# A change to a kernel

A Trainium2 kernel in raw Bass. Each change is traced through the code before it is run; then its result is given, and at the end why.

## The inputs

From the reference program:

~~~python
D_MODEL = 1024
BATCH = 1
SEQ = 512
DEPTH = 1
CONV_DIM = 512
CONV_WIDTH = 3
N_HEADS = 16
N_KV_HEADS = 4
HEAD_DIM = 64
GROUP = N_HEADS // N_KV_HEADS
CMP_LEN = 32
CMP_STRIDE = 16
CMP_HIDDEN = 256
SEL_LEN = 64
SEL_TOP = 16
WINDOW = 512
Q_BLOCK = 64
N_NSA_BRANCHES = 3
D_FF = -(-8 * D_MODEL // (3 * 256)) * 256
EPS = 1e-6
Q_COLS = N_HEADS * HEAD_DIM
KV_COLS = N_KV_HEADS * HEAD_DIM
IN_SIZES = (CONV_DIM, CONV_DIM, CONV_DIM, Q_COLS,
            KV_COLS, KV_COLS, KV_COLS, KV_COLS, KV_COLS, KV_COLS,
            N_NSA_BRANCHES * N_HEADS, D_MODEL, D_MODEL)
IN_COLS = sum(IN_SIZES)
N_MEM = 256
MLA_HEADS = 4
QK_NOPE = 128
QK_ROPE = 64
QK_HEAD = QK_NOPE + QK_ROPE
V_HEAD = 128
Q_LORA = 384
KV_LORA = 256
ROPE_THETA = 10000.0
Q_BLOCK_2 = 128
HG_HEADS = 4
HG_DK = 128
HG_DV = 128
HG_CHUNK = 64
MEM_HEADS = 4
MEM_HEAD_DIM = 128
MLA_WIDTH = MLA_HEADS * V_HEAD
HG_KWIDTH = HG_HEADS * HG_DK
HG_WIDTH = HG_HEADS * HG_DV
MEM_WIDTH = MEM_HEADS * MEM_HEAD_DIM
def setup_inputs(seed=0):
    out = dict(first_inputs(seed))
    for name, value in second_inputs(seed + 1).items():
        if name != "x":
            out[name + "_2"] = value
    return out
def setup_inputs(seed=0):
    import zlib
    import numpy as np
    out = dict(_drawn_inputs(seed))
    spreads = {}
    factors = {'cmp_pos_k': 8.0,
     'q_a_norm_2': 2.721,
     'mla_q_norm_2': 2.776,
     'mla_k_norm_2': 2.769,
     'hg_lb_logits_2': 8.0,
     'hg_out_norm_2': 3.986,
     'mem_q_norm_2': 3.381,
     'mla_out_norm_2': 3.414,
     'mem_out_norm_2': 3.598,
     'norm_ffn_2': 4.468}
    for name, (base, spread) in spreads.items():
        noise = np.random.default_rng([zlib.crc32(name.encode()), seed]).standard_normal(out[name].shape)
        drawn = base * np.exp(spread * noise) if base else spread * noise
        out[name] = __import__('jax').numpy.asarray(drawn.astype(out[name].dtype))
    for name, factor in factors.items():
        out[name] = (out[name] * factor).astype(out[name].dtype)
    return out
~~~

## The kernel

This version passes the check below. Parts that the changes do not touch are left out, as marked.

~~~python
from contextlib import ExitStack
import numpy as np
import concourse.bass as bass
from concourse import mybir
F32 = mybir.dt.float32
F32R = mybir.dt.float32r
I32 = mybir.dt.int32
ALU = mybir.AluOpType
ACT = mybir.ActivationFunctionType
AX = mybir.AxisListType
P = 128
D = 1024
S = 512
TT = S // P
# ... lines 15 to 17 left out
NH, NKV, HD = 16, 4, 64
GROUP = NH // NKV
CMP_LEN, CMP_STRIDE, CMP_HID = 32, 16, 256
NCMP = (S - CMP_LEN) // CMP_STRIDE + 1
# ... lines 22 to 25 left out
NEG = -1e30
FLOOR = -1e29
NMEM = 256
QLORA, KVLORA, ROPE, NOPE, VH = 384, 256, 64, 128, 128
QKH = NOPE + ROPE
# ... lines 31 to 43 left out
CONST_COLS = {}
# ... lines 45 to 47 left out
    CONST_COLS[_name] = (_at, _at + _n)
    _at += _n
NCONST = _at
# ... lines 51 to 59 left out
def shape_constants():
# ... lines 61 to 70 left out
    end = np.arange(NCMP)[None, None, :] * CMP_STRIDE + CMP_LEN - 1
# ... lines 72 to 74 left out
    half = ROPE // 2
# ... lines 76 to 93 left out
        self.sem, self.n = sem, 0
# ... lines 95 to 101 left out
    def __init__(self, name, blocks, panels, chunks, groups, freed_by, cols, rows=P, natural=False,
                 tokens=S, banks=None):
        self.name, self.blocks, self.panels, self.chunks, self.groups = name, blocks, panels, chunks, groups
        self.freed_by, self.cols, self.rows, self.natural, self.tokens = freed_by, cols, rows, natural, tokens
        self.tiles = len(freed_by)
# ... lines 107 to 112 left out
        for n, (panel, tile, _) in enumerate(groups):
# ... lines 114 to 154 left out
def plan(jobs, signals, splits, before, split):
    ends, loads, panel, group = [], [0, 0], 0, 0
    tenant = {}
    for job in jobs:
        if job.name in before:
            for name, n in before[job.name]:
                split[name] = signals["val"].reserve(n)
        if job.name in splits:
            job.split0 = signals["val"].reserve(splits[job.name])
        job.panel0, job.group0, job.load0 = panel, group, list(loads)
        job.free0 = {f: job.split0 if f == "val" else signals[f].n for f in set(job.freed_by)}
        job.tenant0 = {b: tenant.get(b) for b in job.banks}
# ... lines 167 to 178 left out
def freed(job, tile, block):
    f = job.freed_by[tile]
    each = job.freed_by.count(f)
    return job.free0[f] + each * block + job.freed_by[:tile].count(f) + 1
def tile_done(job, tile, block):
    return job.group0 + len(job.groups) * block + job.last_group[tile]
def build(nc, A, out):
# ... lines 186 to 192 left out
    consts = at("consts", [P, NCONST], F32, 48)
# ... lines 194 to 196 left out
    XN, AR, TAIL = 74, 106, 202
# ... lines 198 to 224 left out
    k_cmp = at("k_cmp", [P, NKV * NCMP], F32, XN + 22.25)
    v_cmp = at("v_cmp", [P, NKV, HD], F32, XN + 23)
    hid_cmp = [at(f"hid_cmp{n}", [P, 2, NKV * NCMP], F32, XN + 24 + n) for n in range(2)]
    pT = [[at(f"pT{n}_{b}", [P, S], F32, AR + 72.75 + 8 * n + 2 * b) for b in range(4 - n)] for n in range(2)]
    o_pair = at("o_pair", [P, TT, 2, HD], F32, AR + 86.75)
    o_w = at("o_w", [P, 8, HD], F32, AR + 88.75)
    q_s = at("q_s", [P, S], F32, AR + 90.75)
# ... lines 232 to 294 left out
    with ctx:
        ps = [ctx.enter_context(nc.psum_tensor(f"bank{n}", [P, 512], F32)) for n in range(8)]
# ... lines 297 to 299 left out
        w_hi_done, w_lo_done, gemm_done = sem("w_hi_done"), sem("w_lo_done"), sem("gemm_done")
        signals = {f: Signal(sem(f"{f}_freed")) for f in ("act", "dve")}
# ... lines 302 to 311 left out
        blk_hi_ready, blk_lo_ready = sem("blk_hi_ready"), sem("blk_lo_ready")
        cmp_done, cmp_ready = sem("cmp_done"), sem("cmp_ready")
        q_staged, scores_done, scores_taken, negm_ready, exp_done = (
            sem(n) for n in ("q_staged", "scores_done", "scores_taken", "negm_ready", "exp_done"))
        pT_done, pT_act, pT_dve, pv_done, o_taken, o_part, pair_done = (
            sem(n) for n in ("pT_done", "pT_act", "pT_dve", "pv_done", "o_taken", "o_part", "pair_done"))
# ... lines 318 to 332 left out
        pool_waited, dve_waited = sem("pool_waited"), sem("dve_waited")
        jobs = {}
        for job in make_jobs():
# ... lines 336 to 352 left out
        def mask_of(w):
            a, b = CONST_COLS["causal"]
            return consts[:, b - w:b]
# ... lines 356 to 358 left out
        def panel_view(slot, job, tensors=raw):
# ... lines 360 to 408 left out
        def in2(first, n=512):
# ... lines 410 to 452 left out
        operand_ready = {
# ... lines 454 to 458 left out
            "attn_out": split_wait(SPLIT["o"]), "w_o": split_wait(jobs["attn_out"].split0),
            "up": split_wait(SPLIT["norm_ffn"]), "down": split_wait(jobs["up"].split0),
        }
        def over_blocks(eng, job, body, ahead=0):
# ... lines 463 to 469 left out
        def loads_until(job, i, hh):
            slot = (job.panel0 + hh) % 2 if job.looped else (job.panel0 + job.panels * i + hh) % 2
            if job.looped:
                before = i * (job.panels // 2) + len([x for x in range(hh) if (hh - x) % 2 == 0]) + 1
            else:
                n = job.panels * i + hh
                before = len([x for x in range(n + 1) if (n - x) % 2 == 0])
            return slot, job.load0[slot] + job.loads * before
        def end_before(job, i, hh):
# ... lines 479 to 484 left out
            return job.group0 + g * (i - 1) + job.end_of_panel[hh - 2 + job.panels]
        def sp_job(sp, name):
            job = jobs[name]
            def block(i):
                for hh in range(job.panels):
                    p = job.panel0 + job.panels * i + hh
                    slot = loads_until(job, 0 if job.looped else i, hh)[0]
                    if not isinstance(p, int) or p >= 2:
                        sp.wait_ge(w_lo_done, p - 1)
                    for dst, src in load_of[name](panel_view(slot, job), i, hh):
                        sp.dma_start(dst, src).then_inc(raw_loaded[slot], 16)
            over_blocks(sp, job, block)
        def pool_job(pool, name):
            job = jobs[name]
            def block(i):
                for hh in range(job.panels):
                    p = job.panel0 + job.panels * i + hh
                    slot, n = loads_until(job, i, hh)
                    pool.wait_ge(raw_loaded[slot], n * 16)
                    e = end_before(job, i, hh)
                    if e is not None:
                        pool.wait_ge(gemm_done, e)
                    if not isinstance(i, int):
                        pool.sem_inc(pool_waited, 1)
                    src = raw[slot][:, 0:job.used]
                    hi, lo = w_hi[slot][:, 0:job.used], w_lo[slot][:, 0:job.used]
                    pool.tensor_scalar(hi, src, 1.0, 1.0, ALU.mult, ALU.mult).then_inc(w_hi_done, 1)
                    pool.wait_ge(w_hi_done, p + 1)
                    pool.tensor_tensor(lo, src, hi.bitcast(F32), ALU.subtract).then_inc(w_lo_done, 1)
            over_blocks(pool, job, block)
        def pe_job(pe, name, between=()):
            job = jobs[name]
# ... lines 517 to 523 stand in the diff
                        opened.add(panel)
                        pe.wait_ge(w_lo_done, p + 1)
                    bank = ps[job.banks[tile]]
                    first = tile not in started
                    if first:
                        started.add(tile)
                        if not isinstance(i, int) or i > 0:
                            pe.wait_ge(signals[job.freed_by[tile]].sem, freed(job, tile, i - 1))
                        elif job.tenant0[job.banks[tile]]:
                            f, n = job.tenant0[job.banks[tile]]
                            pe.wait_ge(signals[f].sem, n)
                    last_of_tile = (panel, tile) == [(a, b) for a, b, _ in job.groups if b == tile][-1]
                    hi, lo = panel_view(slot, job, w_hi), panel_view(slot, job, w_lo)
                    for n, (k, K) in enumerate(ks):
                        if K not in seen:
                            seen.add(K)
# ... lines 540 to 546 stand in the diff
                            pe.matmul(o, a, hi[:, k, :], start=begin, stop=False)
                            pe.matmul(o, a, lo[:, k, :], start=False, stop=False)
                            mm = pe.matmul(o, b, hi[:, k, :], start=False, stop=end)
                        else:
                            o = bank[:, 0:job.tokens]
                            a = hi[:, k, P * tile:P * tile + P] if job.cols > P else hi[:, k, :]
                            b = lo[:, k, P * tile:P * tile + P] if job.cols > P else lo[:, k, :]
# ... lines 554 to 561 stand in the diff
            act.wait_ge(val_ready, n + 1)
            act.activation(dst, val[slot][:, 0:dst.shape[-1]] if src is None else src, ACT.Copy).then_inc(hi_ready, 1)
        def val_free(dve, n):
            if not isinstance(n, int) or n >= 2:
                dve.wait_ge(lo_ready, n - 1)
        def dve_lo(dve, n, dst, hi, src=None, slot=None):
            dve.wait_ge(hi_ready, n + 1)
            dve.tensor_tensor(dst, val[slot][:, 0:dst.shape[-1]] if src is None else src, hi.bitcast(F32),
                              ALU.subtract).then_inc(lo_ready, 1)
        norms = {}
        def add_norm(name, src, dst, gain_name, chunks, split0, ready, tokens=S, width=None):
# ... lines 573 to 576 left out
        add_norm("ffn", h, (xn_hi, xn_lo), "g_ffn", KC, SPLIT["norm_ffn"],
                 lambda c: (signals["dve"].sem, freed(jobs["w_o"], c % 4, c // 4)))
        add_norm("final", h, (h, None), "g_final", KC, None,
                 lambda c: (signals["dve"].sem, freed(jobs["down"], c % 2, c // 2)))
# ... lines 581 to 583 left out
        add_norm("cq", cq, (cq_hi, cq_lo), "q_a", 3, SPLIT["cq"],
                 lambda c: (signals["act"].sem, freed(jobs["lat_a"], c, 0)))
        add_norm("ckv", ckv, (ckv_hi, ckv_lo), "kv_a", 2, SPLIT["ckv"],
                 lambda c: (signals["act"].sem, freed(jobs["lat_b"], 0, 0)))
# ... lines 588 to 590 left out
        for n in range(H2):
            k_ = mem_k[:, n, :]
            add_parts(f"mem_k{n}", [(k_, k_, gain("mem_k"), k_)], P, NMEM,
                      lambda c: (signals["act"].sem, freed(jobs["mem_k"], 3, 0)))
        for n in range(H2):
            q_ = mq[:, n, :]
            add_parts(f"mem_q{n}", [(q_, q_, gain("mem_q"), q_)], P, S,
                      lambda c: (signals["act"].sem, freed(jobs["mq"], 3, 0)))
        for n in range(H2):
            r_ = slice(ROPE * (n % 2), ROPE * (n % 2) + ROPE)
            q_, qr_, k_, kr_ = qn[:, n, :], qr[r_, n // 2, :], kn[:, n, :], krh[r_, n // 2, :]
            add_parts(f"q{n}", [(q_, q_, gain("mla_q"), q_), (qr_, qr_, gain("mla_q", 1)[r_, :], qr_)], QKH, S,
                      lambda c: (signals["act"].sem, freed(jobs["uq_rope"], 1, 0)))
            add_parts(f"k{n}", [(k_, k_, gain("mla_k"), k_), (kr[0:ROPE, :], krb[r_, :], None, kr_)], QKH, S,
                      lambda c: (signals["act"].sem, freed(jobs["ukv_k"], 3, 0)))
        add_norm("ffn_2", h, (xn_hi, xn_lo), "norm_ffn", KC, SPLIT["norm_ffn_2"],
                 lambda c: (signals["dve"].sem, freed(jobs["w_out"], c % 4, c // 4)))
        def parts_of(m):
            N = m["tokens"]
# ... lines 610 to 613 left out
        def act_norm(act, name):
            m = norms[name]
            N = m["tokens"]
            for c, (src, *_) in enumerate(parts_of(m)):
# ... lines 618 to 622 left out
                rows = src.shape[0]
                act.activation(sq[k % 2][0:rows, 0:N], src, ACT.Square).then_inc(sq_ready, 1)
            act.wait_ge(sq_used, m["sq0"] + m["chunks"])
            bank = ps[4 + m["n"] % 2][:, 0:N]
            act.activation(bank, bank, ACT.Sqrt, scale=1.0 / m["width"], bias=const("eps")).then_inc(root_ready, 1)
# ... lines 628 to 630 left out
        def pe_norm(pe, name):
            m = norms[name]
            N = m["tokens"]
            if m["n"] >= 2:
                pe.wait_ge(rstd_ready, m["n"] - 1)
            for c, (src, *_) in enumerate(parts_of(m)):
                k = m["sq0"] + c
                rows = src.shape[0]
# ... lines 639 to 641 left out
        def dve_step(dve, ins):
            ins.then_inc(step.sem, 1)
# ... lines 644 to 650 left out
        def dve_norm(dve, name):
            m = norms[name]
            N = m["tokens"]
# ... lines 654 to 660 left out
            if s0 is None:
                done = m["done"]
                for _, src, g, dst in parts_of(m):
                    a = dst.start_partition()
                    rr = r[a:a + dst.shape[0], 0:N]
                    if g is None:
                        ins = dve.tensor_tensor(dst, src, rr, ALU.mult)
                    else:
                        ins = dve.scalar_tensor_tensor(dst, src, g, rr, ALU.mult, ALU.mult)
                    ins.then_inc(done, 1)
                return
            for c in range(m["chunks"]):
                val_free(dve, s0 + c)
                dve.scalar_tensor_tensor(val[(s0 + c) % 2][:, 0:N], m["src"][:, c, 0:N], gain(m["gain"], c),
                                         r[:, 0:N], ALU.mult, ALU.mult).then_inc(val_ready, 1)
                if c:
                    dve_lo(dve, s0 + c - 1, m["dst"][1][:, c - 1, :], m["dst"][0][:, c - 1, :], slot=(s0 + c - 1) % 2)
            c = m["chunks"] - 1
            dve_lo(dve, s0 + c, m["dst"][1][:, c, :], m["dst"][0][:, c, :], slot=(s0 + c) % 2)
        PACK = [[(3, 0)], [(2, 0), (0, 384)], [(1, 0)]]
        POFF = {3: 0, 2: 512, 0: 896, 1: 1024}
        UNITS = 2 * NH
# ... lines 683 to 710 stand in the diff
                TURN.append((c, b, "act" if b in (0, 3) else "dve"))
        TACT = sum(e == "act" for *_, e in TURN)
        TDVE = len(TURN) - TACT
        def turn_index(c, b):
            return [x[:2] for x in TURN].index((c, b))
        def pT_taken(it, k):
            if k < 0:
                k, it = k + len(TURN), it - 1
            e = TURN[k][2]
            n = sum(x[2] == e for x in TURN[:k]) + 1
            return (pT_act, TACT * it + n) if e == "act" else (pT_dve, TDVE * it + n)
        def prob_item(c, i):
            return prob[c][:, POFF[i]:POFF[i] + P * (i + 1)]
        def prob_cmp(c, i):
            return prob[c][:, 1280 + NCMP * i:1280 + NCMP * (i + 1)]
        def turn(pe, it, c, b):
            k = turn_index(c, b)
            if not (isinstance(it, int) and it == 0 and k < 2):
                sg, n = pT_taken(it, k - 2)
                pe.wait_ge(sg, n)
            bank = ps[4 + k % 2]
            if b == 3:
                for i in range(TT):
                    mm = pe.transpose(bank[0:NCMP, P * i:P * i + P], prob_cmp(c, i), ident)
            else:
                for i, off in PACK[b]:
                    for kt in range(i + 1):
                        mm = pe.transpose(bank[:, off + P * kt:off + P * kt + P],
                                          prob_item(c, i)[:, P * kt:P * kt + P], ident)
            mm.then_inc(pT_done, 1)
        def o_slot(c, i, cmp=False):
            bank = ps[6 + c % 2]
            at_ = i if (c % 2 or cmp) else 4 + i
            return bank[:, HD * at_:HD * at_ + HD]
        def pv(pe, a, it, c, b):
            sg, n = pT_taken(it, turn_index(c, b))
            pe.wait_ge(sg, n)
            g = 2 * a + c // 2
            src = pT[c % 2][b]
            if b == 3:
                for i in range(TT):
                    mm = pe.matmul(o_slot(c, i, True), src[0:NCMP, P * i:P * i + P], v_cmp[0:NCMP, g, :],
                                   start=True, stop=True)
                return mm
            col = 256 * (c % 2) + HD * g
            for i, off in PACK[b]:
                for kt in range(i + 1):
# ... lines 758 to 779 stand in the diff
                pe.wait_ge(val_ready, SPLIT["o"] + it)
            for i in range(TT):
                mm = pe.transpose(ps[3][:, P * i:P * i + P], o_pair[:, i, :, :].rearrange("p a d -> p (a d)"), ident)
            mm.then_inc(pair_done, 1)
        def pairs(eng, body):
            for a in range(2):
                body(a, 4 * a)
                with eng.Fori(4 * a + 1, 4 * a + 4) as it:
                    body(a, it)
        def pe_attention(pe):
            pe.wait_ge(cmp_ready, 2)
            pe.wait_ge(signals["act"].sem, freed(jobs["cmp_v"], 1, 0))
# ... lines 792 to 829 stand in the diff
            un = 4 * it + c
            act.wait_ge(negm_ready, un + 1)
            for i in range(TT):
                if c % 2 == 0:
                    act.activation(prob_cmp(c, i), prob_cmp(c, i), ACT.Exp, bias=mstat(1, c)[:, i:i + 1],
                                   scale=SCALE, accum_out=mstat(2, c)[:, i:i + 1])
            for i in (3, 2, 0, 1):
                n = i + 4 * (1 - c % 2)
                ins = act.activation(prob_item(c, i), prob_item(c, i), ACT.Exp, bias=mstat(1, c)[:, n:n + 1],
                                     scale=SCALE, accum_out=mstat(2, c)[:, n:n + 1])
            ins.then_inc(exp_done, 1)
# ... lines 841 to 888 stand in the diff
            un = 4 * it + c
            items = 4 if c % 2 else 8
            s0 = att_step0[0] + STEPS * un
            l, w = mstat(2, c)[:, 0:items], mstat(3, c)[:, 0:items]
            dve.wait_ge(exp_done, un + 1)
            dve.tensor_scalar(w, l, 1e-30, None, ALU.max).then_inc(step.sem, 1)
            dve.wait_ge(step.sem, s0 + 1)
            dve.reciprocal(l, w).then_inc(step.sem, 1)
            dve.wait_ge(step.sem, s0 + 2)
            head = it + 4 * a + 4 * (c // 2)
            g = gates[:, :, :].rearrange("p (b h) i -> p h b i", b=3)[:, head, (2 if c % 2 else 0):(3 if c % 2 else 2), :]
            dve.tensor_tensor(w.rearrange("p (b i) -> p b i", i=TT), l.rearrange("p (b i) -> p b i", i=TT), g,
                              ALU.mult).then_inc(step.sem, 1)
        def dve_combine(dve, it, c):
            un = 4 * it + c
            items = 4 if c % 2 else 8
            dve.wait_ge(step.sem, att_step0[0] + STEPS * un + 3)
            dve.wait_ge(pv_done, un + 1)
            w = mstat(3, c)[:, 0:items].unsqueeze(2).to_broadcast([P, items, HD])
            dve.tensor_tensor(o_w[:, 0:items, :], ps[6 + c % 2][:, 0:HD * items].rearrange("p (n d) -> p n d", d=HD),
                              w, ALU.mult).then_inc(o_taken, 1)
            dve.wait_ge(o_taken, un + 1)
            dst = o_pair[:, :, c // 2, :]
            if c == 0 and not (isinstance(it, int) and it == 0):
                dve.wait_ge(pair_done, it)
            if c % 2:
                dve.wait_ge(o_part, un)
                dve.tensor_tensor(dst, dst, o_w[:, 0:4, :], ALU.add).then_inc(o_part, 1)
            else:
# ... lines 918 to 953 stand in the diff
            v = t[:, :, :].rearrange("p h s -> p (h s)").rearrange("p (b a m) -> p b a m", a=2, m=m)
            return v[:, :, 0, :], v[:, :, 1, :]
        def level_mask(n):
            a, _ = CONST_COLS["level"]
            return consts[:, a + P * n:a + P * n + P].unsqueeze(1).to_broadcast([P, TT, P])
        def act_level(act, n):
            act.wait_ge(level_moved, n + 1)
# ... lines 961 to 970 left out
        def dve_level_mul(dve, n):
            dve.wait_ge(level_exp, n + 1)
            if n == LEVELS:
                dve.tensor_tensor(kt_[:], kt_[:], hk[:], ALU.mult)
                dve.tensor_tensor(qt[:], qt[:], hq[:], ALU.mult).then_inc(level_mul, 1)
                return
            k1, q2 = halves(kt_, n)[0], halves(qt, n)[1]
            if n:
                dve.tensor_tensor(k1, k1, halves(hk, n)[0], ALU.mult)
            else:
                dve.tensor_copy(k1, halves(hk, n)[0])
            dve.tensor_tensor(q2, q2, halves(hq, n)[1], ALU.mult).then_inc(level_mul, 1)
            m = 1 << n
            (p1, p2), (s1, _) = halves(pre, n), halves(suf, n)
            B = p1.shape[1]
            dve_step(dve, dve.tensor_tensor(s1, s1, p2[:, :, m - 1:m].to_broadcast([P, B, m]), ALU.add))
            dve.tensor_tensor(p2, p2, p1[:, :, m - 1:m].to_broadcast([P, B, m]), ALU.add).then_inc(level_moved, 1)
# ... lines 988 to 999 left out
        def dve_level_keep(dve, n):
            for j in range(H2):
# ... lines 1002 to 1005 left out
                if n < 0:
                    ins = dve.tensor_tensor(dst, src, level_mask(0), ALU.mult)
                else:
                    dve.wait_ge(level_kept, at_ - 3)
                    ins = dve.copy_predicated(dst, level_mask(n + 1).bitcast(I32), src)
                ins.then_inc(level_kept, 1)
        def dve_recurrence_inputs(dve):
# ... lines 1013 to 1022 left out
            for t in range(H2):
                dve.wait_ge(signals["act"].sem, freed(jobs["f"], t, 0))
                dve.tensor_scalar(hk[:, t, :], hk[:, t, :], rest[:, t:t + 1], lb[:, t:t + 1],
                                  ALU.mult, ALU.add).then_inc(f_ready, 1)
# ... lines 1027 to 1029 left out
            dve.tensor_scalar(hk[:], hk[:], -1.0, 1.0, ALU.mult, ALU.add).then_inc(hk_ready, 1)
            dve.wait_ge(signals["act"].sem, freed(jobs["hq"], 3, 0))
# ... lines 1032 to 1072 left out
        def dve_chunks(dve):
            dve.wait_ge(gemm_done, tile_done(jobs["g"], 3, 0))
            for c in range(3):
# ... lines 1076 to 1081 left out
                for j in range(H2):
                    ins = dve.scalar_tensor_tensor(state[:, j, :], state[:, j, :], decay[:, j, c:c + 1],
# ... lines 1084 to 1088 left out
        def act_rows(act, n):
# ... lines 1090 to 1093 left out
            for k in range(f["parts"]):
                src = f["y"][:, k // 4, P * (k % 4):P * (k % 4) + P] if n == 0 else f["y"][:, k, :]
                dst = squares[0][:, k // 4, P * (k % 4):P * (k % 4) + P] if n == 0 else squares[1][:, k, :]
                ins = act.activation(dst, src, ACT.Square, accum_out=ssq[:, k:k + 1])
# ... lines 1098 to 1101 left out
        def dve_rows(dve, n):
# ... lines 1103 to 1105 left out
            for i in range(TT):
                y = f["y"][:, i, :]
                if n == 0:
                    v_ = y.rearrange("p (h e) -> p h e", e=P)
                    ins = dve.tensor_tensor(v_, v_, rinv[:, 4 * i:4 * i + 4].unsqueeze(2).to_broadcast([P, H2, P]), ALU.mult)
                else:
                    ins = dve.tensor_scalar(y, y, rinv[:, i:i + 1], None, ALU.mult)
# ... lines 1113 to 1124 left out
        def dve_rows_out(dve, n):
            f = FIN[n]
            for j in range(4):
# ... lines 1128 to 1130 left out
                if n == 0:
                    ins = dve.scalar_tensor_tensor(val[k % 2][:, :], ps[3][:, :], gain(f["gain"], j), sg[:, j, :],
                                                   ALU.mult, ALU.mult)
                else:
                    ins = dve.tensor_scalar(val[k % 2][:, :], ps[3][:, :], gain(f["gain"], j), None, ALU.mult)
# ... lines 1136 to 1186 left out
        for n in range(2 * H2):
            mla, j = n < H2, n % H2
            pack = CAUSAL_PACK if mla else MEM_PACK
            units2.append(dict(n=n, mla=mla, head=j, pack=pack, score0=n_score, turn0=n_turn,
                               off=POFF if mla else {i: 256 * i for i in range(4)},
                               scale=(QKH if mla else P) ** -0.5))
# ... lines 1193 to 1218 left out
        def dve_max2(dve, w):
# ... lines 1220 to 1222 left out
            for b, items in enumerate(w["pack"]):
                k = w["score0"] + b
                dve.wait_ge(scores2, k + 1)
                for i, off, width in items:
                    a_, _ = CONST_COLS["causal"]
                    mask = mask_of(width) if w["mla"] else consts[:, a_:a_ + width]
                    ins = dve.tensor_tensor_reduce(out=item2(w, i, width), in0=ps[k % 3][:, off:off + width], in1=mask,
                                                   scale=1.0, scalar=NEG, op0=ALU.add, op1=ALU.max,
                                                   accum_out=mstat(0, n % 4)[:, i:i + 1])
                ins.then_inc(taken2, 1)
            dve.wait_ge(taken2, w["score0"] + len(w["pack"]))
            dve.tensor_scalar(mstat(1, n % 4)[:, 0:TT], mstat(0, n % 4)[:, 0:TT], FLOOR, -w["scale"],
                              ALU.max, ALU.mult).then_inc(negm2, 1)
        def act_exps2(act, w):
            n = w["n"]
            act.wait_ge(negm2, n + 1)
            for items in w["pack"]:
                for i, _, width in items:
                    x = item2(w, i, width)
                    ins = act.activation(x, x, ACT.Exp, bias=mstat(1, n % 4)[:, i:i + 1], scale=w["scale"],
                                         accum_out=mstat(2, n % 4)[:, i:i + 1])
            ins.then_inc(exp2, 1)
        def pe_tpv2(pe, w):
            n, j = w["n"], w["head"]
            pe.wait_ge(exp2, n + 1)
            rows = v2 if w["mla"] else mem_v
# ... lines 1249 to 1339 left out
        def act_hi_from(act, n, dst, src):
            act.activation(dst, src, ACT.Copy).then_inc(hi_ready, 1)
        def act_mlp(act, name, norm):
            act_norm(act, norm)
            job = jobs[name]
            def silus(i):
                for t in range(2):
                    n = job.split0 + 2 * i + t
                    act.wait_ge(val_ready, n - 1)
                    act.wait_ge(gemm_done, tile_done(job, t, i))
# ... lines 1350 to 1354 left out
        def dve_mlp(dve, name, down, norm):
            dve_norm(dve, norm)
            job = jobs[name]
            def products(i):
                for t in range(2):
                    dve.wait_ge(signals["act"].sem, freed(job, t, i))
                    dve.wait_ge(gemm_done, tile_done(job, t + 2, i))
                    val_free(dve, job.split0 + 2 * i + t)
                    dve.tensor_tensor(val[(job.split0 + t) % 2][:, :], ps[t + 2][:, :], silu[:, t, :],
                                      ALU.mult).then_inc(val_ready, 1)
                for t in range(2):
                    n = job.split0 + 2 * i + t
                    dve_lo(dve, n, hid_lo[:, 2 * i + t, :], hid_hi[:, 2 * i + t, :], slot=(job.split0 + t) % 2)
            over_blocks(dve, job, products)
            job = jobs[down]
            def adds(i):
                for t in range(2):
                    dve.wait_ge(gemm_done, tile_done(job, t, i))
                    dve.tensor_tensor(h[:, 2 * i + t, :], ps[t][:, :], h[:, 2 * i + t, :],
                                      ALU.add).then_inc(signals["dve"].sem, 1)
            over_blocks(dve, job, adds)
        def act_take(act, name, dsts, func=ACT.Copy):
            job = jobs[name]
            for t, dst in enumerate(dsts):
                act.wait_ge(gemm_done, tile_done(job, t, 0))
                act.activation(dst, ps[job.banks[t]][:, 0:dst.shape[-1]], func).then_inc(signals["act"].sem, 1)
        OUT = out[0].rearrange("(t p) d -> p t d", p=P)
        def out_bank(t, half):
            return (2 * t + half + 2) % 8
# ... lines 1384 to 1386 left out
        def _(sp):
            for job in order:
                sp_job(sp, job.name)
            for t in range(TT):
                sp.wait_ge(out_act, t + 1)
                sp.wait_ge(out_dve, t + 1)
                sp.dma_start(OUT[:, t, :], out_rows[:, t, :]).then_inc(out_sent, 16)
            sp.wait_ge(out_sent, 16 * TT)
        @block.gpsimd
        def _(pool):
# ... lines 1397 to 1402 stand in the diff
        def _(act):
            act.dma_start(x_rows[:], A["x"][0].rearrange("(t p) d -> p t d", p=P)).then_inc(x_loaded, 16)
            act.dma_start(consts[:], A["consts"]).then_inc(consts_loaded, 16)
            for name, key in (("g_mix", "g_mix"), ("g_ffn", "g_ffn"), ("g_final", "g_final")):
                r = GAIN_ROWS[name]
                src = A[key] if key == "g_final" else A[key][0]
                act.dma_start(gain_rows[r:r + 8, :], src.rearrange("(c p) -> c p", p=P)).then_inc(gains_loaded, 16)
            n_rows = 3
# ... lines 1411 to 1418 left out
            for name, key in (("mla_q", "mla_q_norm_2"), ("mla_k", "mla_k_norm_2")):
# ... lines 1420 to 1422 left out
                for half in range(2):
                    act.dma_start(gain_rows[r + 1:r + 2, ROPE * half:ROPE * half + ROPE],
# ... lines 1425 to 1442 left out
            def copies(i):
                for t in range(4):
                    act.wait_ge(gemm_done, tile_done(job, t, i))
                    act.activation(bch[:, 4 * i + t, :], ps[t][:, :], ACT.Copy).then_inc(signals["act"].sem, 1)
            over_blocks(act, job, copies)
            job = jobs["gate_attn"]
            for i in range(2):
                for t in range(4):
                    act.wait_ge(gemm_done, tile_done(job, t, i))
# ... lines 1452 to 1457 left out
            for i in range(2):
                for t in range(4):
# ... lines 1460 to 1462 left out
                    act.wait_ge(gemm_done, tile_done(job, t, i))
                    act.activation(sig[:, n % 2, :], ps[t][:, :], ACT.Sigmoid).then_inc(signals["act"].sem, 1)
            job = jobs["q"]
            for i in range(2):
                for t in range(4):
                    act.wait_ge(gemm_done, tile_done(job, t, i))
                    act.activation(q[:, 4 * i + t, :], ps[t][:, :], ACT.Copy).then_inc(signals["act"].sem, 1)
            job = jobs["k"]
            for t in range(4):
                act.wait_ge(gemm_done, tile_done(job, t, 0))
                act.activation(kT[:, t, :], ps[t][:, :], ACT.Copy).then_inc(signals["act"].sem, 1)
            act.wait_ge(signals["dve"].sem, freed(jobs["kv_cmp"], 1, 0))
            act.activation(blk_hi[0][:], blk[0][:].rearrange("p j h n -> p j (h n)"), ACT.Copy).then_inc(blk_hi_ready, 1)
            job = jobs["v"]
            for t in range(4):
                act.wait_ge(gemm_done, tile_done(job, t, 0))
                act.activation(v_rows[:, t, :], ps[t][:, :], ACT.Copy).then_inc(signals["act"].sem, 1)
# ... lines 1480 to 1551 left out
        def _(dve):
# ... lines 1553 to 1590 left out
            for t in range(4):
# ... lines 1592 to 1594 left out
                for half in range(2):
                    head = 2 * (t % 2) + half
                    rows = ps[t][64 * half:64 * half + 64, :].rearrange("p (n l) -> p l n", l=CMP_STRIDE)
                    for e in range(2):
                        for jj in range(2):
                            src = rows[:, e:CMP_STRIDE:2, jj:jj + NCMP]
                            dst = blk[kv][64 * e:64 * e + 64, 8 * jj:8 * jj + 8, head, :]
                            add = gains[64 * e:64 * e + 64, pos + 8 * jj:pos + 8 * jj + 8]
                            ins = dve.tensor_tensor(dst, src, add.unsqueeze(2).to_broadcast([64, 8, NCMP]), ALU.add)
# ... lines 1604 to 1681 left out
        def _(pe):
# ... lines 1683 to 1794 left out
~~~

## The check

Each version is built for the chip and then run in the instruction-level simulator with its race detector on. The run must end, and the outputs must be finite and agree with the reference within bounds. A version can fail by a data race, a semaphore race, a deadlock, NaN or inf, wrong values, a read of memory that it has not written, or a refusal by the build. The simulator fills memory that was never written with NaN and refuses most reads of bytes that still belong to an earlier tile. The race detector takes semaphore waits and drains, with what follows from them, as order. Queue order serves between TensorE's matmuls and transposes, except in the row-tile case below; on another engine it does not order a compute instruction's write after an earlier compute instruction's read, whatever the distance. It also counts as data races, when nothing orders them, two engines on one PSUM bank and 32-partition quadrant, reads included; two matmuls from different row tiles of one tiling mode into one bank and quadrant; and two Pool instructions in which different Q7 cores both read or both write the same 16 partitions, the cores being counted from each operand's start partition. A wait on an engine's compute instruction covers its earlier compute instructions. Most reads of SBUF or PSUM bytes last written under another tensor's name are refused, padding included.

## Change 1, to the kernel above

~~~diff
--- before.py
+++ after.py
@@ -517,7 +517,15 @@
             seen = set()
             def block(i):
                 opened, started = set(), set()
-                for panel, tile, ks in job.groups:
+                todo = job.groups
+                spread = isinstance(i, int) and i == 0 and name in operand_ready and len(job.groups[0][2]) > 1 \
+                    and job.panels < 4
+                if spread:
+                    now = [x for x in todo if x[0] == 0]
+                    todo = [(0, t, [ks[n]]) for n in range(len(now[0][2])) for _, t, ks in now] + [
+                        x for x in todo if x[0]]
+                for panel, tile, ks in todo:
+                    whole = not (spread and panel == 0)
                     p = job.panel0 + job.panels * i + panel
                     slot = loads_until(job, 0 if job.looped else i, panel)[0]
                     if panel not in opened:
@@ -540,7 +548,8 @@
                             if name in operand_ready:
                                 pe.wait_ge(*operand_ready[name](K))
                         xh, xl = chunk(name, K)
-                        begin, end = first and n == 0, last_of_tile and n == len(ks) - 1
+                        last_k = n == len(ks) - 1 if whole else K == job.groups[0][2][-1][1]
+                        begin, end = first and n == 0, last_of_tile and last_k
                         if job.natural:
                             o = bank[:, 0:job.cols]
                             a, b = xh[:, P * tile:P * tile + P], xl[:, P * tile:P * tile + P]
@@ -554,8 +563,9 @@
                             pe.matmul(o, a, xh, start=begin, stop=False)
                             pe.matmul(o, a, xl, start=False, stop=False)
                             mm = pe.matmul(o, b, xh, start=False, stop=end)
-                    mm.then_inc(gemm_done, 1)
-                    if between and tile == job.tiles - 1:
+                    if last_k:
+                        mm.then_inc(gemm_done, 1)
+                    if last_k and between and tile == job.tiles - 1:
                         between[panel]()
             over_blocks(pe, job, block)
         def act_hi(act, n, dst, src=None, slot=None):
@@ -683,28 +693,27 @@
         SCALE = HD ** -0.5
         def unit_parts(c):
             return 64 * (c // 2), c % 2
-        def qk_unit(pe, a, it, c):
+        def qk_bank(pe, a, it, c, b):
             r, win = unit_parts(c)
             un = 4 * it + c
             rows = slice(r, r + 64)
             kt = kT[:, 2 * win + a, :]
-            if c == 0:
-                pe.wait_ge(q_staged, it + 1)
-            for b in range(3):
-                n = 3 * un + b
-                bank = ps[(3 * c + b) % 3]
-                if not isinstance(n, int) or n >= 3:
-                    pe.wait_ge(scores_taken, n - 2)
-                for i, off in PACK[b]:
-                    w = P * (i + 1)
-                    mm = pe.matmul(bank[:, off:off + w], q_s[rows, P * i:P * i + P], kt[rows, 0:w],
-                                   start=True, stop=True)
-                if b == 2 and not win:
-                    g = 2 * a + c // 2
-                    for i in range(TT):
-                        mm = pe.matmul(bank[:, 256 + NCMP * i:256 + NCMP * (i + 1)], q_s[rows, P * i:P * i + P],
-                                       k_cmp[rows, NCMP * g:NCMP * (g + 1)], start=True, stop=True)
-                mm.then_inc(scores_done, 1)
+            if b == 0 and not win:
+                pe.wait_ge(q_staged, 2 * it + c // 2 + 1)
+            n = 3 * un + b
+            bank = ps[(3 * c + b) % 3]
+            if not isinstance(n, int) or n >= 3:
+                pe.wait_ge(scores_taken, n - 2)
+            for i, off in PACK[b]:
+                w = P * (i + 1)
+                mm = pe.matmul(bank[:, off:off + w], q_s[rows, P * i:P * i + P], kt[rows, 0:w],
+                               start=True, stop=True)
+            if b == 2 and not win:
+                g = 2 * a + c // 2
+                for i in range(TT):
+                    mm = pe.matmul(bank[:, 256 + NCMP * i:256 + NCMP * (i + 1)], q_s[rows, P * i:P * i + P],
+                                   k_cmp[rows, NCMP * g:NCMP * (g + 1)], start=True, stop=True)
+            mm.then_inc(scores_done, 1)
         TURN = []
         for c in range(4):
             for b in range(3 if c % 2 else 4):
@@ -758,22 +767,33 @@
                     mm = pe.matmul(o_slot(c, i), src[:, off + P * kt:off + P * kt + P], v_rows[:, kt, col:col + HD],
                                    start=kt == 0, stop=kt == i)
             return mm
-        def tpv_unit(pe, a, it, c):
-            un = 4 * it + c
-            pe.wait_ge(exp_done, un + 1)
-            turn(pe, it, c, 0)
-            turn(pe, it, c, 1)
-            if not isinstance(un, int) or un >= 2:
-                pe.wait_ge(o_taken, un - 1)
-            pv(pe, a, it, c, 0)
-            turn(pe, it, c, 2)
-            pv(pe, a, it, c, 1)
-            if c % 2 == 0:
-                turn(pe, it, c, 3)
-            mm = pv(pe, a, it, c, 2)
-            if c % 2 == 0:
-                mm = pv(pe, a, it, c, 3)
-            mm.then_inc(pv_done, 1)
+        def pe_slot(pe, products, scores):
+            if products:
+                a, it, c = products
+                un = 4 * it + c
+                pe.wait_ge(exp_done, un + 1)
+                turn(pe, it, c, 0)
+            if scores:
+                qk_bank(pe, *scores, 0)
+            if products:
+                turn(pe, it, c, 1)
+                if not isinstance(un, int) or un >= 2:
+                    pe.wait_ge(o_taken, un - 1)
+                pv(pe, a, it, c, 0)
+                turn(pe, it, c, 2)
+            if scores:
+                qk_bank(pe, *scores, 1)
+            if products:
+                pv(pe, a, it, c, 1)
+                if c % 2 == 0:
+                    turn(pe, it, c, 3)
+            if scores:
+                qk_bank(pe, *scores, 2)
+            if products:
+                mm = pv(pe, a, it, c, 2)
+                if c % 2 == 0:
+                    mm = pv(pe, a, it, c, 3)
+                mm.then_inc(pv_done, 1)
         def pe_pair(pe, it):
             pe.wait_ge(o_part, 4 * it + 4)
             if not isinstance(it, int) or it > 0:
@@ -792,38 +812,29 @@
             def body(a, it):
                 before = not (isinstance(it, int) and it == 0)
                 prev = 0 if isinstance(it, int) and it == 4 else a
-                qk_unit(pe, a, it, 0)
-                if before:
-                    tpv_unit(pe, prev, it - 1, 2)
-                qk_unit(pe, a, it, 1)
-                if before:
-                    tpv_unit(pe, prev, it - 1, 3)
-                qk_unit(pe, a, it, 2)
+                pe_slot(pe, (prev, it - 1, 2) if before else None, (a, it, 0))
+                pe_slot(pe, (prev, it - 1, 3) if before else None, (a, it, 1))
+                pe_slot(pe, (a, it, 0), (a, it, 2))
                 if before:
                     pe_pair(pe, it - 1)
-                tpv_unit(pe, a, it, 0)
-                qk_unit(pe, a, it, 3)
-                tpv_unit(pe, a, it, 1)
+                pe_slot(pe, (a, it, 1), (a, it, 3))
             pairs(pe, body)
-            tpv_unit(pe, 1, 7, 2)
-            tpv_unit(pe, 1, 7, 3)
+            pe_slot(pe, (1, 7, 2), None)
+            pe_slot(pe, (1, 7, 3), None)
             pe_pair(pe, 7)
-        def take_pT(eng, which, it, c):
+        def take_pT(eng, it, c, b):
             un = 4 * it + c
-            if not isinstance(un, int) or un >= 2:
+            k = turn_index(c, b)
+            if b in (0, 1) and (not isinstance(un, int) or un >= 2):
                 eng.wait_ge(pv_done, un - 1)
-            for b in range(3 if c % 2 else 4):
-                k = turn_index(c, b)
-                if TURN[k][2] != which:
-                    continue
-                eng.wait_ge(pT_done, len(TURN) * it + k + 1)
-                rows = NCMP if b == 3 else P
-                w = 256 if b == 2 else 512
-                dst, src = pT[c % 2][b][0:rows, 0:w], ps[4 + k % 2][0:rows, 0:w]
-                if which == "act":
-                    eng.activation(dst, src, ACT.Copy).then_inc(pT_act, 1)
-                else:
-                    eng.tensor_copy(dst, src).then_inc(pT_dve, 1)
+            eng.wait_ge(pT_done, len(TURN) * it + k + 1)
+            rows = NCMP if b == 3 else P
+            w = 256 if b == 2 else 512
+            dst, src = pT[c % 2][b][0:rows, 0:w], ps[4 + k % 2][0:rows, 0:w]
+            if TURN[k][2] == "act":
+                eng.activation(dst, src, ACT.Copy).then_inc(pT_act, 1)
+            else:
+                eng.tensor_copy(dst, src).then_inc(pT_dve, 1)
         def mstat(kind, c):
             return stat[:, kind, c, :]
         def act_exps(act, it, c):
@@ -841,48 +852,49 @@
         def act_pair(act, it):
             act.wait_ge(pair_done, it + 1)
             act.activation(oT[:, it, :], ps[3][:, :], ACT.Copy).then_inc(val_ready, 1)
+        def act_slot(act, products, probs, pair=None):
+            if products:
+                take_pT(act, *products, 0)
+            if pair is not None:
+                act_pair(act, pair)
+            if probs:
+                act_exps(act, *probs)
+            if products and products[1] % 2 == 0:
+                take_pT(act, *products, 3)
         def act_attention(act):
             def body(a, it):
                 before = not (isinstance(it, int) and it == 0)
-                if before:
-                    take_pT(act, "act", it - 1, 2)
-                act_exps(act, it, 0)
-                if before:
-                    take_pT(act, "act", it - 1, 3)
-                act_exps(act, it, 1)
-                if before:
-                    act_pair(act, it - 1)
-                take_pT(act, "act", it, 0)
-                act_exps(act, it, 2)
-                take_pT(act, "act", it, 1)
-                act_exps(act, it, 3)
+                act_slot(act, (it - 1, 2) if before else None, (it - 1, 3) if before else None)
+                act_slot(act, (it - 1, 3) if before else None, (it, 0))
+                act_slot(act, (it, 0), (it, 1))
+                act_slot(act, (it, 1), (it, 2), pair=it - 1 if before else None)
             pairs(act, body)
-            take_pT(act, "act", 7, 2)
-            take_pT(act, "act", 7, 3)
+            act_slot(act, (7, 2), (7, 3))
+            act_slot(act, (7, 3), None)
             act_pair(act, 7)
-        def dve_max(dve, it, c):
+        def dve_max(dve, it, c, b):
             un = 4 * it + c
             items = 4 if c % 2 else 8
-            if not isinstance(un, int) or un >= 4:
+            if b == 0 and (not isinstance(un, int) or un >= 4):
                 dve.wait_ge(pv_done, un - 3)
-            for b in range(3):
-                dve.wait_ge(scores_done, 3 * un + b + 1)
-                if not isinstance(un, int):
-                    dve.sem_inc(dve_waited, 1)
-                bank = ps[(3 * c + b) % 3]
-                todo = [(bank[:, off:off + P * (i + 1)], prob_item(c, i), mask_of(P * (i + 1)), i + items - 4)
-                        for i, off in PACK[b]]
-                if b == 2 and items == 8:
-                    a_, b_ = CONST_COLS["cmp"]
-                    todo += [(bank[:, 256 + NCMP * i:256 + NCMP * (i + 1)], prob_cmp(c, i),
-                              consts[:, a_ + NCMP * i:a_ + NCMP * (i + 1)], i) for i in range(TT)]
-                for src, dst, mask, n in todo:
-                    ins = dve.tensor_tensor_reduce(out=dst, in0=src, in1=mask, scale=1.0, scalar=NEG,
-                                                   op0=ALU.add, op1=ALU.max, accum_out=mstat(0, c)[:, n:n + 1])
-                ins.then_inc(scores_taken, 1)
-            dve.wait_ge(scores_taken, 3 * un + 3)
-            dve.tensor_scalar(mstat(1, c)[:, 0:items], mstat(0, c)[:, 0:items], FLOOR, -SCALE,
-                              ALU.max, ALU.mult).then_inc(negm_ready, 1)
+            dve.wait_ge(scores_done, 3 * un + b + 1)
+            if not isinstance(un, int):
+                dve.sem_inc(dve_waited, 1)
+            bank = ps[(3 * c + b) % 3]
+            todo = [(bank[:, off:off + P * (i + 1)], prob_item(c, i), mask_of(P * (i + 1)), i + items - 4)
+                    for i, off in PACK[b]]
+            if b == 2 and items == 8:
+                a_, b_ = CONST_COLS["cmp"]
+                todo += [(bank[:, 256 + NCMP * i:256 + NCMP * (i + 1)], prob_cmp(c, i),
+                          consts[:, a_ + NCMP * i:a_ + NCMP * (i + 1)], i) for i in range(TT)]
+            for src, dst, mask, n in todo:
+                ins = dve.tensor_tensor_reduce(out=dst, in0=src, in1=mask, scale=1.0, scalar=NEG,
+                                               op0=ALU.add, op1=ALU.max, accum_out=mstat(0, c)[:, n:n + 1])
+            ins.then_inc(scores_taken, 1)
+            if b == 2:
+                dve.wait_ge(scores_taken, 3 * un + 3)
+                dve.tensor_scalar(mstat(1, c)[:, 0:items], mstat(0, c)[:, 0:items], FLOOR, -SCALE,
+                                  ALU.max, ALU.mult).then_inc(negm_ready, 1)
         STEPS = 3
         att_step0 = []
         def dve_weigh(dve, a, it, c):
@@ -918,36 +930,47 @@
                 dve.tensor_tensor(dst, o_w[:, 0:4, :], o_w[:, 4:8, :], ALU.add).then_inc(o_part, 1)
         def dve_attention(dve):
             att_step0.append(step.reserve(STEPS * UNITS))
-            def finish(a, it, c):
-                take_pT(dve, "dve", it, c)
-                dve_weigh(dve, a, it, c)
-                dve_combine(dve, it, c)
+            def slot(products, scores, combined):
+                if scores:
+                    dve_max(dve, *scores, 0)
+                if products:
+                    a, it, c = products
+                    take_pT(dve, it, c, 1)
+                    take_pT(dve, it, c, 2)
+                if combined:
+                    dve_combine(dve, *combined)
+                if scores:
+                    dve_max(dve, *scores, 1)
+                    dve_max(dve, *scores, 2)
+                if products:
+                    dve_weigh(dve, *products)
             def body(a, it):
                 before = not (isinstance(it, int) and it == 0)
                 prev = 0 if isinstance(it, int) and it == 4 else a
-                dve_max(dve, it, 0)
-                if before:
-                    finish(prev, it - 1, 2)
-                dve_max(dve, it, 1)
-                if before:
-                    finish(prev, it - 1, 3)
-                dve_max(dve, it, 2)
-                finish(a, it, 0)
-                dve_max(dve, it, 3)
-                finish(a, it, 1)
+                slot((prev, it - 1, 2) if before else None, (it, 0), (it - 1, 1) if before else None)
+                slot((prev, it - 1, 3) if before else None, (it, 1), (it - 1, 2) if before else None)
+                slot((a, it, 0), (it, 2), (it - 1, 3) if before else None)
+                slot((a, it, 1), (it, 3), (it, 0))
             pairs(dve, body)
-            finish(1, 7, 2)
-            finish(1, 7, 3)
+            slot((1, 7, 2), None, (7, 1))
+            slot((1, 7, 3), None, (7, 2))
+            dve_combine(dve, 7, 3)
         def pool_stage_q(pool):
             def body(a, it):
-                if isinstance(it, int) and it == 0:
-                    pool.wait_ge(signals["act"].sem, freed(jobs["q"], 3, 1))
-                    pool.wait_ge(blk_lo_ready, 2)
-                else:
-                    pool.wait_ge(scores_done, 12 * it)
-                    if not isinstance(it, int):
-                        pool.sem_inc(pool_waited, 1)
-                pool.tensor_copy(q_s[:, :], q[:, it, :]).then_inc(q_staged, 1)
+                for half in range(2):
+                    rows = slice(64 * half, 64 * half + 64)
+                    if isinstance(it, int) and it == 0:
+                        pool.wait_ge(signals["act"].sem, freed(jobs["q"], 3, 1))
+                        pool.wait_ge(blk_lo_ready, 2)
+                        pool.wait_ge(w_lo_done, jobs["attn_out"].panel0)
+                        if half:
+                            pool.wait_ge(q_staged, half)
+                    else:
+                        pool.wait_ge(scores_done, 12 * it - 6 * (1 - half))
+                        pool.wait_ge(q_staged, 2 * it + half)
+                        if not isinstance(it, int):
+                            pool.sem_inc(pool_waited, 1)
+                    pool.tensor_copy(q_s[rows, :], q[rows, it, :]).then_inc(q_staged, 1)
             pairs(pool, body)
         def halves(t, n):
             m = 1 << n
@@ -1397,6 +1420,7 @@
             for name in SET1:
                 pool_job(pool, name)
             pool_stage_q(pool)
+            pool.wait_ge(q_staged, 2 * 8)
             for job in order[len(SET1):]:
                 pool_job(pool, job.name)
         @block.scalar
~~~

### Trace

1. The hunks, in order.
 - `pe_job`: for block 0 of some jobs, the panel-0 groups become one group per (chunk, tile). `stop`, `gemm_done` and `between` are tied to `last_k`.
 - `qk_unit` becomes `qk_bank`: one of banks 0-2 per call, waiting on `q_staged` at `2 * it + c // 2 + 1`.
 - `tpv_unit` becomes `pe_slot`: turns (banks 4/5), products (6/7) and scores (0-2) are interleaved.
 - `take_pT` handles one `b` per call.
 - `act_slot` has a new order of takes, exps and pair copy.
 - `dve_max` handles one `b` per call.
 - The DVE `slot` runs combine one unit late.
 - `pool_stage_q` copies q_s in two 64-row halves.
 - Pool gains a wait for `q_staged` 16.

2. Spread, counts. With ks of length 4 and tiles 0-3, the new list is (0,t,[k0]) for t=0..3, then k1, k2, k3. `first` holds only at a tile's k0, so `start` is raised once. `last_k` holds at k3, tiles 0..3 in order, so `gemm_done` gets four increments in the old group order. `tile_done` and `end_before` keep their numbers, and `between[panel]` is called once, after the last tile. This needs every tile of panel 0 to have the ks of `job.groups[0]`; the group tables are left out.

3. Spread, banks. Does a tile now start in a bank too early? Each tile's first visit still waits on `freed`/`tenant0`, so banks held by earlier jobs are covered. Banks used outside jobs are different. Formerly tile 3 started after every panel-0 operand wait; now it starts after K=0 alone.
 For attn_out, if it uses bank 3, the last reader is `act_pair(7)`. The printed attention bodies hold no hi copy of oT, so hi(0) is presumably queued on ACT after attention. The wait on split 0 would then cover `act_pair(7)` through `dve.wait_ge(hi_ready, n + 1)`, since a wait on an engine's compute instruction covers its earlier compute instructions.

4. The same question for `dve_rows_out`: it reads `ps[3]` for j=0..3, and a later job on bank 3 waiting only for chunk 0 would not be ordered after the j=3 read. w_out is the candidate. Its banks, its panel count, its presence in `operand_ready` and the place of the transposes are left out. This stays an open risk.

5. q_s. Half 0 of pair `it` waits `scores_done` >= 12it-6, that is, units 0 and 1 of pair it-1, the readers of rows 0-63. Half 1 waits 12it. For it=1 these are 6 and 12. PE c=0 waits `q_staged` 2it+1, and c=2 waits 2it+2. c=1 and c=3 follow on the same queue. Bytes and counts agree.

6. Pool cores. Half 1 starts at partition 64, so its cores, counted from the start, differ from those of a 128-row instruction. Ahead of it, `pool.wait_ge(w_lo_done, jobs["attn_out"].panel0)` covers the SET1 panels if attn_out is the first job after them. Each half waits for its predecessor (`q_staged, half`; later `2 * it + half`), and 16 is waited for before the next `pool_job`. These waits separate the differing core maps.

7. Scores. (3c+b)%3 = b, so the bank is b. `scores_taken` >= n-2 means item n-3, the same bank one unit earlier, has been read. This also orders row tile 0 (c=1) against row tile 64 (c=2) in one bank.

8. Turns. There are 14, so k%2 keeps its parity over pairs. ACT takes (0,0),(0,3),(1,0),(2,0),(2,3),(3,0); DVE takes each unit's 1, then 2. Both follow TURN order, so the `pT_taken` values hold. pT reuse: b=0 (ACT) and b=1 (DVE) wait `pv_done` un-1, and b=3 and b=2 follow on the same engine under that wait.

9. Slot progress, it=1. PE slot 0 needs exp_done 3, made in ACT slot 3 of it=0. PE then writes scores (1,0,b0), turn (2,1), pv 0 with o_taken 1 (combine of unit 0, DVE slot 3 of it=0), and turn (2,2) after ACT's take of b=0. pv(2,3) needs ACT's b=3 take, queued behind exps(0,3), whose negm came from DVE slot 3 of it=0. DVE slot 0 runs max b0, takes 1 and 2, combine(0,1) after PE's previous slot, then max b1 and b2. No cycle appears; PE, ACT and DVE each need only earlier or already issued parts.

10. Pair copy. DVE slot 2 runs combine(it-1,3), giving `o_part` 4it. PE pairs after its slot 2, giving `pair_done` it. DVE slot 3's combine(it,0) waits for that, and ACT copies in slot 3 after a take whose turn follows the PE pair. The next PE pair waits `val_ready`. Bank 3 and o_pair are ordered.

11. Statistics and prob. Weigh order is un = 0,1,2,... and combine(un-1) stands before weigh(un), waiting for step s0(un-1)+3, so the step numbers stay exact. Does combine(un) overwrite o_w while the add of un-1 still reads it? Weigh(un) is queued after that add, and combine(un) waits on weigh(un)'s last step, which covers it.
 mstat(2,c) is rewritten by exps(it,c) after negm(it,c). Weigh(it-1,2) is in slot 0 and negm(it,2) in slot 2, and c=3 has slots 1 and 3, so those reads are covered. mstat(0,c) and mstat(1,c) are rewritten after weigh(it-1,c) waited on exp_done. prob[c] waits for `pv_done` un-3 at b=0.

12. Pair 4 and the tail. At it=4, `prev` is 0, so units 14 and 15 use a=0; in the loop over 5..7, it-1 belongs to a=1. The tail gives units 30 and 31 on PE; exps(7,3) and both takes on ACT; combines 29, 30, 31 on DVE, giving `o_part` 32 for `pe_pair(7)`.

13. Loop waits. Pool now has two register waits before `sem_inc(pool_waited)`, the form `pool_job` also has. `12*it - 6` is at least 6 from it=1. The 64-row copies at partition 64 stay in SBUF, which Pool can reach.

14. Weighing. The attention schedule closes in every place traced. The riskiest new access is a spread tile's early write into a bank that non-job code used; for attn_out the hi/lo chain after `act_pair(7)` would close it, and for w_out the deciding lines are hidden. The next risk is an uneven ks table. The printed lines show no fault, so the forecast is a pass, with a data race on a PSUM bank as the first alternative.

Verdict before the run: it passes the check (chance of passing: 72 in 100).

### Result

The version passed the check.

## Why change 1 passed

A near version failed with a data race:

~~~text
RaceCondition: Serialization hazard (Pool instruction with Q7 core 4 reading SBUF partitions 64-79 then Pool instruction with Q7 core 0 reading SBUF partitions 64-79): the earlier instruction is Pool instruction #67 and engine Pool is only synchronized with Pool instructions through #66 when the current instruction issues; two Q7 cores both reading, or both writing, the same 16 SBUF partitions at the same time can corrupt data and hang the Pool engine (seen on trn2 hardware). Make the Pool engine wait for the earlier instruction's completion before it issues the current one.
Earlier instruction:
[cut]
~~~

From that version to this one:

~~~diff
--- before.py
+++ after.py
@@ -963,6 +963,10 @@
                         pool.wait_ge(signals["act"].sem, freed(jobs["q"], 3, 1))
                         pool.wait_ge(blk_lo_ready, 2)
+                        pool.wait_ge(w_lo_done, jobs["attn_out"].panel0)
+                        if half:
+                            pool.wait_ge(q_staged, half)
                     else:
                         pool.wait_ge(scores_done, 12 * it - 6 * (1 - half))
+                        pool.wait_ge(q_staged, 2 * it + half)
                         if not isinstance(it, int):
                             pool.sem_inc(pool_waited, 1)
@@ -1417,4 +1421,5 @@
                 pool_job(pool, name)
             pool_stage_q(pool)
+            pool.wait_ge(q_staged, 2 * 8)
             for job in order[len(SET1):]:
                 pool_job(pool, job.name)
~~~

The place most easily broken is the new half copy on Pool. `pool.tensor_copy(q_s[rows, :], q[rows, it, :])` with `half` 1 starts at partition 64, so core 0 serves partitions 64-79. In a full-height `pool_job` instruction, starting at 0, core 4 serves them.

The checker's rule, printed in its message, forbids two Q7 cores both reading, or both writing, the same 16 partitions unless Pool waits for the earlier instruction. The Trainium skill's GPSIMD page agrees that consecutive Pool instructions are no barrier between cores.

The near version lacked the added waits. Its message has core 4, then core 0, reading 64-79, with Pool synchronized through #66 and not #67. Likely #67 is the last SET1 `pool.tensor_tensor(lo, ...)`: `pool.wait_ge(w_hi_done, p + 1)` covers Pool only through the `hi` instruction before it. `pool.wait_ge(w_lo_done, jobs["attn_out"].panel0)` now covers it.

After the copies the order is reversed, core 0 then core 4, and `pool.wait_ge(q_staged, 2 * 8)` closes it: eight pairs of two halves give 16. Removing that line alone is not run. Between the two halves themselves this hazard does not arise, since cores 0-3 take 0-63 in one half and 64-127 in the other. But `pool.wait_ge(q_staged, half)` before half 1 also covers #67, because a wait on the half 0 copy covers Pool's earlier instructions; the run does not show which of the two waits was needed.

The trace in hindsight. The forecast was right. Step 6 decided it: it met the differing core maps and quoted the `w_lo_done` wait and the wait for 16. Its `w_lo_done` part rested on attn_out being the first job after SET1, which is left out; it did not note that the `q_staged` wait before half 1 covers the SET1 instructions as well. Step 14 ranked a spread tile's early bank write as the riskiest access, while the near run failed on Pool.

Step 12 is false in "both takes on ACT": the tail calls `take_pT` three times there, for (7,2,0), (7,2,3) and (7,3,0).

Steps 2, 3 and 4 rested on left-out group tables, banks and `operand_ready` entries, and step 3 guessed where the hi copy of oT stands. The pass settles for the simulator that neither uneven ks nor the bank 3 doubt broke this build; on the chip both are not run.

To carry over. When a full-height Pool instruction is split so that an operand starts at another partition, recount the Q7 cores from that start and check that Pool waits for completion at both borders with instructions of a different start.
